# A change to a kernel

A Trainium2 kernel in raw Bass. Each change is traced through the code before it is run; then its result is given, and at the end why.

## The inputs

From the reference program:

~~~python
D_MODEL = 1024
BATCH = 1
SEQ = 256
DEPTH = 1
GRID_W = 64
CTX_LEN = 256
EPS = 1e-6
N_MOD = 6
SGU_WIDTH = 1024
SGU_CHUNK = 128
SGU_GROUPS = 8
SGU_GROUP_DIM = SGU_WIDTH // SGU_GROUPS
GLA_HEADS = 4
GLA_KEY_DIM = D_MODEL // 2
GLA_VAL_DIM = D_MODEL
GLA_HEAD_K = GLA_KEY_DIM // GLA_HEADS
GLA_HEAD_V = GLA_VAL_DIM // GLA_HEADS
GLA_RANK = 16
GLA_GATE_NORMALIZER = 16.0
GLA_CHUNK = 64
D_FF = 2816
CONV_K = 3
IN_SPLITS = (SGU_WIDTH, SGU_WIDTH, GLA_KEY_DIM, GLA_VAL_DIM, D_MODEL, D_MODEL, GLA_KEY_DIM, GLA_VAL_DIM, 2 * GLA_RANK)
D_IN = sum(IN_SPLITS)
OFF_KVG = sum(IN_SPLITS[:6])
DEPTH_2 = 2
N_MIXERS = 2
N_META = 16
GDN_HEADS = 8
GDN_HEAD_DIM = 128
GDN_WIDTH = GDN_HEADS * GDN_HEAD_DIM
GDN_CONV = 4
CHUNK = 64
META_PAD = (-N_META) % CHUNK
SC_WIDTH = D_MODEL
SC_CONV = 3
FFN_CONV = 3
N_LAYERS_A = (DEPTH_2 + 1) // 2
N_LAYERS_B = DEPTH_2 // 2
ALPHA = (2.0 * DEPTH_2) ** 0.25
BETA_INIT = (8.0 * DEPTH_2) ** -0.25
LN_EPS = 1e-5
RMS_EPS = 1e-6
L2_EPS = 1e-6
def setup_inputs(seed=0):
    out = dict(first_inputs(seed))
    for name, value in second_inputs(seed + 1).items():
        if name != "x":
            out[name + "_2"] = value
    return out
def setup_inputs(seed=0):
    import zlib
    import numpy as np
    out = dict(_drawn_inputs(seed))
    spreads = {}
    factors = {'c_ctx': 3.712,
     'b_ada': 4.296,
     'sgu_ln_g': 7.745,
     'sgu_ln_b': 64.0,
     'sgu_b': 3.903,
     'gla_b2': 8.0,
     'gla_norm_g': 4.202,
     'ffn_conv_b': 8.0,
     'a_norm_2': 22.965}
    for name, (base, spread) in spreads.items():
        noise = np.random.default_rng([zlib.crc32(name.encode()), seed]).standard_normal(out[name].shape)
        drawn = base * np.exp(spread * noise) if base else spread * noise
        out[name] = __import__('jax').numpy.asarray(drawn.astype(out[name].dtype))
    for name, factor in factors.items():
        out[name] = (out[name] * factor).astype(out[name].dtype)
    return out
~~~

## The kernel

This version passes the check below. Parts that the changes do not touch are left out, as marked.

~~~python
from contextlib import ExitStack
import numpy as np
import concourse.bass as bass
from concourse import mybir
F32 = mybir.dt.float32
F32R = mybir.dt.float32r
I32 = mybir.dt.int32
ALU = mybir.AluOpType
ACT = mybir.ActivationFunctionType
ds = bass.ds
P = 128
D = 1024
KD = D // P
N1 = 256
META = 16
N2 = META + N1
FF = 2816
KF = FF // P
# ... lines 19 to 24 left out
SLOTS = 4
UB = 8
CHUNKS = [(0, 16), (16, 128), (144, 128)]
# ... lines 28 to 43 left out
UNIT0, TILE0 = {}, {}
_u = _t = 0
for _name, _tiles, _units in LINEARS:
    UNIT0[_name], TILE0[_name] = _u, _t
# ... lines 48 to 56 left out
def bass_two_blocks(nc, a, out):
    ctx = ExitStack()
    with ctx:
        base = nc.sbuf_base + (-nc.sbuf_base) % 64
        where = [base]
        def at(name, shape, offset, dt=F32):
            return nc.alloc_sbuf_tensor_at(name, shape, dt, offset=offset)
# ... lines 64 to 71 left out
        w_hi = sb("w_hi", [P, SLOTS, UB, P], F32R)
        w_lo = sb("w_lo", [P, SLOTS, UB, P], F32R)
# ... lines 74 to 83 left out
        mod = sb("mod", [P, 2, 48])
# ... lines 85 to 88 left out
        gain = sb("gain", [P, 3, KD])
        eps6 = sb("eps6", [P, 2])
        part_sum = sb("part_sum", [P, N2])
# ... lines 92 to 100 left out
        rstd = sb("rstd", [P, 2 * N1])
# ... lines 102 to 104 left out
        sq = sb("sq", [P, KD, N2])
        arena = where[0]
# ... lines 107 to 158 left out
        ucv = at("ucv", [P, KD, N2], arena)
        row_move, row_sq, row_std, row_mean = (at(f"row_{n}", [P, N2], off + 8704 + 1088 * i)
                                               for i, n in enumerate(("move", "sq", "std", "mean")))
        cols = at("cols", [P, 4, 4], off + 8704 + 4352)
# ... lines 163 to 168 stand in the diff
        kr = at("kr", [P, HN, N2], arena)
        sz = at("sz", [P, HN, N2], arena)
        qr = at("qr", [P, HN, N2], arena + 8704)
        ksq = at("ksq", [P, HN, N2], area_s)
# ... lines 173 to 180 left out
        for c in (1, 2):
            o_ = arena + 17408 + 12288 * (c - 1)
            B = {n: at(f"{n}{c}", [P, HN, P], o_ + 4096 * i) for i, n in enumerate(("mt", "tt", "uu"))}
# ... lines 184 to 217 left out
        banks = [ctx.enter_context(nc.psum_tensor(f"bank{i}", [P, 512], F32)) for i in range(8)]
        def sems(names):
            return [sem(n) for n in names.split()]
        landed = [sem(f"landed{i}") for i in range(SLOTS)]
        hi_ready, lo_ready, unit_used, banks_free = sems("hi_ready lo_ready unit_used banks_free")
# ... lines 223 to 232 left out
        part_seq, sum_seq, sum_ready, warm, sq_seq, var_ready, mean_sq = sems("part_seq sum_seq sum_ready warm sq_seq var_ready mean_sq")
# ... lines 234 to 236 left out
        cols_ready, conv_scaled, val_scaled, rows_back, h_scaled = sems(
            "cols_ready conv_scaled val_scaled rows_back h_scaled")
        cx_scaled, v_ready, u_gated, tile_summed = sems("cx_scaled v_ready u_gated tile_summed")
        sq_ready, ms_ready, std_ready, mean_ready, cent_ready, normed = sems(
            "sq_ready ms_ready std_ready mean_ready cent_ready normed")
        split_hi, split_ready = sems("split_hi split_ready")
# ... lines 243 to 262 left out
        og01_ready, og01_hi, og2_ready = sems("og01_ready og01_hi og2_ready")
        stage_done = sem("stage_done")
        taken = {b: sem(f"bank{b}_taken") for b in (0, 1, 4, 5, 6, 7)}
        out_ready, stored = sems("out_ready stored")
# ... lines 267 to 273 stand in the diff
        half0 = (a_hi[:, :, 0:N1], a_lo[:, :, 0:N1])
        half1 = (a_hi[:, :, N1:], a_lo[:, :, N1:])
        def pair_bank(k):
            return banks[4 + k % 4][:, (k // 4) * N1:(k // 4 + 1) * N1]
        COLS0 = {"up1": 0, "b_cx": 2 * KF, "b_b": 2 * KF + 16, "up2": 2 * KF + 24}
# ... lines 279 to 282 left out
        def out_of(name):
            return TILE0[name] + TILES_OF[name] + 4
        GROUP0, GROUPS = UNIT0["w_v"] + SLOTS, 4
        reset = banks[6][:, :]
# ... lines 287 to 292 stand in the diff
            return (pair + 1) * TAPS[i] + (TAPS0[i] + TAPS[i] // 2 - 1)
        def banks_of(pair):
            return 2 * (pair % 4), 2 * (pair % 4) + 1
        def pairs(engine, first, last, step):
# ... lines 297 to 339 left out
        def _(sp):
            def small(dst, src, s):
                sp.dma_start(dst, src).then_inc(s, 16)
            def unit(src, s):
                sp.dma_start(w_raw[:, s], src).then_inc(landed[s], 16)
# ... lines 345 to 348 left out
            for j in range(4):
                if j >= 2:
                    sp.wait_ge(ada_done, j - 1)
                for half in range(2):
                    ks_ = slice(4 * half, 4 * half + 4)
                    sp.dma_start(adab[j % 2][:, ks_], a["w_ada_first"][j][:, ks_]).then_inc(ada_in[j % 2][half], 16)
# ... lines 355 to 366 left out
            def ada_rows(p):
                ring = ADA_RING[p]
                if ring in ADA_RING[:p]:
                    last = max(i for i in range(p) if ADA_RING[i] == ring)
                    sp.wait_ge(row_used, last + 1)
                sp.dma_start(adaw[ring][:], a["w_ada"][p].rearrange("p t d -> p (t d)").rearrange("p (t d) -> p t d", t=2)) \
                    .then_inc(row_in[ring], 16)
            u0 = 0
            for name, parts in STREAMS:
                if parts is None:
                    with sp.Fori(0, 2) as it:
                        for j in range(4):
                            for b, (k0, kn) in enumerate(DOWN_SPLIT):
                                n = 3 * j + b
                                sp.wait_ge(lo_ready, it * 12 + (u0 + n - 3))
                                unit_src = a[name][ds(it * 4 + j, 1), :, k0:k0 + kn] \
                                    .rearrange("o p k m -> (o p) k m")
# ... lines 384 to 389 stand in the diff
                        small(wba[:, :, 0:HN], a["w_ba"][:, :, HN:], gdn_in)
                        small(wba[:, :, 32:], a["w_ba"][:, :, 0:HN], gdn_in)
                        small(sel[:], a["sel"], gdn_in)
                        small(pick[:], a["pick"], gdn_in)
# ... lines 394 to 397 left out
                n = sum(TILES_OF[x_] for x_ in parts)
                first = 0
                if u0 == 0:
                    def slot_units(first_unit, last_unit):
                        for u in range(first_unit, last_unit):
                            sp.wait_ge(lo_ready, u - 3)
                            stream_unit(name, u, u % SLOTS)
                    def group_blocks(g):
                        u = GROUP0 + SLOTS * g
                        for j in range(4):
                            ks_ = slice(2 * j, 2 * j + 2)
                            sp.wait_ge(block_lo, 8 * (g - 1) + 2 * j + 2)
                            sp.dma_start(w_raw[:, :, ks_], a[name][u:u + SLOTS, :, ks_].rearrange("o p k m -> p o k m")) \
                                .then_inc(landed[j], 16)
                    sp.wait_ge(std_ready, 2)
                    sp.wait_ge(ada_done, 3)
# ... lines 414 to 423 left out
                    sp.wait_ge(ada_done, 4)
                    ada_rows(6)
                    sp.wait_ge(w2_clear, 1)
# ... lines 427 to 443 left out
                    sp.wait_ge(kd_ready, 2)
# ... lines 445 to 491 left out
        def _(pe):
# ... lines 493 to 501 left out
            def begin(cols, ops, split, tiles, beside=None):
                for k in range(KD):
                    pe.wait_ge(split_hi, 8 * split + k + 1)
                    for s in range(tiles):
                        tk = cols[s]
                        mm(banks[s][:, tk], w_hi[:, s, k], ops[0][:, k, tk], start=(k == 0), stop=False)
                        mm(banks[s][:, tk], w_lo[:, s, k], ops[0][:, k, tk], start=False, stop=False)
                    pe.wait_ge(split_ready, 8 * split + k + 1)
                    for s in range(tiles):
                        tk = cols[s]
                        ins = mm(banks[s][:, tk], w_hi[:, s, k], ops[1][:, k, tk], start=False, stop=(k == KD - 1))
                        if k == KD - 1:
                            ins.then_inc(unit_used, 1)
                    if beside is not None:
                        beside(k)
            def fill(n):
                for _ in range(n):
                    mm(banks[3][:, 0:P], ident[:], ident[:], start=True, stop=True)
            def lin(name, n, ops, split=None, its=None, tiles=None, beside=None, together=0, first=0):
                u0, t0 = UNIT0[name], TILE0[name]
                if together:
                    pe.wait_ge(lo_ready, u0 + together)
                    pe.wait_ge(banks_free, t0 + together)
                    begin([slice(first, n)] * together, ops, split, together, beside)
                    last = tiles[1] if tiles else SLOTS
                    if together < last:
                        lin(name, n, ops, tiles=(together, last), first=first)
                    if not tiles and its is None:
                        lin(name, n, ops, its=(1, TILES_OF[name] // 4), first=first)
                    return
                def tile(it, s):
                    pe.wait_ge(lo_ready, it * 4 + (u0 + s + 1))
                    pe.wait_ge(banks_free, it * 4 + (t0 + s + 1))
                    m = 0
                    for k in range(KD):
                        if s == 0 and split is not None:
                            pe.wait_ge(split_ready, 8 * split + k + 1)
                        for w_, x_ in ((w_hi, ops[0]), (w_hi, ops[1]), (w_lo, ops[0])):
                            ins = mm(banks[s][:, first:n], w_[:, s, k], x_[:, k, first:n], start=(m == 0), stop=(m == 3 * KD - 1))
                            m += 1
                    ins.then_inc(unit_used, 1)
                if tiles:
                    for t in range(*tiles):
                        tile(t // SLOTS, t % SLOTS)
                    return
                with pe.Fori(*(its or (0, TILES_OF[name] // 4))) as it:
                    for s in range(SLOTS):
                        tile(it, s)
            def up(i, n, ops, split, conv0=0, val0=0, norm=None):
                u0, t0 = UNIT0[f"up{i}"], TILE0[f"up{i}"]
                def tile(bank, s, split=None):
                    m = 0
                    tk = (slice(conv0, n), slice(val0, n))[s % 2]
                    for k in range(KD):
                        if split is not None:
                            pe.wait_ge(split_ready, 8 * split + k + 1)
                        for w_, x_ in ((w_hi, ops[0]), (w_hi, ops[1]), (w_lo, ops[0])):
                            ins = mm(banks[bank][:, tk], w_[:, s, k], x_[:, k, tk], start=(m == 0), stop=(m == 3 * KD - 1))
                            m += 1
                    ins.then_inc(unit_used, 1)
                def pair_of_tiles(pair, p, early=False):
                    conv, val = banks_of(p)
                    s = 2 * (p % 2)
                    pe.wait_ge(lo_ready, pair * 2 + (u0 + 1))
                    if not early:
                        pe.wait_ge(conv_seq, convolved(i, pair - 4))
                    tile(conv, s)
                    pe.wait_ge(lo_ready, pair * 2 + (u0 + 2))
                    if not early:
# ... lines 571 to 584 stand in the diff
                        if t < 6:
                            pe.wait_ge(banks_free, t0 + t - 3)
                        else:
                            pe.wait_ge(std_ready, norm + 1)
                        tile(t, t % SLOTS, split if t == 0 else None)
                        if t == 0:
                            statistics(norm)
                pairs(pe, 4, KF, pair_of_tiles)
            def down(i, n, its=(0, 2), first=0):
                name = f"down{i}"
                u0, t0 = UNIT0[name], TILE0[name]
                with pe.Fori(*its) as it:
                    for j in range(4):
                        pe.wait_ge(banks_free, it * 4 + (t0 + j + 1))
                        m = 0
                        for b, (k0, kn) in enumerate(DOWN_SPLIT):
                            s = (3 * j + b) % 4
                            pe.wait_ge(lo_ready, it * 12 + (u0 + 3 * j + b + 1))
                            for k in range(kn):
                                if j == 0:
                                    pe.wait_ge(g_ready, KF * i + k0 + k + 1)
                                for w_, x_ in ((w_hi, g_hi), (w_hi, g_lo), (w_lo, g_hi)):
                                    ins = mm(banks[j][:, first:n], w_[:, s, k], x_[:, k0 + k, first:n],
                                             start=(m == 0), stop=(m == 3 * KF - 1))
                                    m += 1
                            ins.then_inc(unit_used, 1)
            def claim_tile(i, name, t):
                if t < 4:
                    pe.wait_ge(banks_free, TILE0[name] + t + 1)
                elif t == 7:
                    pe.wait_ge(moved, i - LN0 + 1)
            def down_tiles(j, first, tiles):
                i, name = LN0 + 1, f"down{j}"
                u0 = UNIT0[name]
                for t in tiles:
                    claim_tile(i, name, t)
                    m = 0
                    for b, (k0, kn) in enumerate(DOWN_SPLIT):
                        s = (3 * t + b) % 4
                        pe.wait_ge(lo_ready, u0 + 3 * t + b + 1)
# ... lines 625 to 631 left out
                        ins.then_inc(unit_used, 1)
            def mixer_tiles(i, name, ops, first, tiles, split=None):
                u0 = UNIT0[name]
                for t in tiles:
                    s = t % SLOTS
                    pe.wait_ge(lo_ready, u0 + t + 1)
# ... lines 638 to 656 left out
            def b_cx_tiles():
                u0, t0 = UNIT0["b_cx"], TILE0["b_cx"]
# ... lines 659 to 671 left out
            def b_b_tiles():
                u0, t0 = UNIT0["b_b"], TILE0["b_b"]
# ... lines 674 to 685 left out
            def rms(i):
                pe.wait_ge(part_seq, 9 * (i - RMS_F) + 9)
                mm(banks[5][:, 0:N1], over_d, part_sum[:, 0:N1], start=True, stop=False)
                for t in (3, 7):
                    pe.wait_ge(sq_ready, 8 * i + t + 1)
                    ins = mm(banks[5][:, 0:N1], over_d, sq[:, t, 0:N1], start=False, stop=(t == 7))
                ins.then_inc(ms_ready, 1)
# ... lines 693 to 886 left out
            def output_squares():
                for b in range(2):
                    pe.wait_ge(banks_free, TILE0["oms"] + b + 1)
# ... lines 890 to 906 left out
            lin("w_u", N1, half0, tiles=(0, 1))
            keys(1, (2, 3))
            lin("w_u", N1, half0, tiles=(1, 4))
            states(1)
            lin("w_u", N1, half0, tiles=(4, 8))
            lin("w_r", N1, half0, tiles=(0, 4))
            spatial()
            lin("w_r", N1, half0, tiles=(4, 8))
            outputs()
            lin("w_ga", N1, half0)
            output_squares()
            lin("w_gb", N1, half0)
# ... lines 919 to 927 stand in the diff
                for b in BANKS[name]:
                    if TURN[name, b]:
                        pe.wait_ge(taken[b], TURN[name, b])
            def claimed(name, cols, rows):
                for (heads, dst), b in zip(heads_in(name, cols, rows), BANKS[name]):
# ... lines 933 to 938 left out
            def a_in(first, last):
                lin("a_in", N2, whole2, tiles=(first, last), first=Z0 if first >= 24 else 0)
# ... lines 941 to 945 left out
            def broadcast_g(c):
                c0, cn = CHUNKS[c]
                for heads, dst in claimed(f"g{c}", cn, cn):
                    for i in range(dst.shape[1]):
                        ins = mm(dst[:, i], sel[:, heads.start + i, 0:cn], tok[:, 1, c0:c0 + cn], start=True, stop=True)
                ins.then_inc(stage_done, 1)
            def products(name, c, src):
                c0, cn = CHUNKS[c]
# ... lines 954 to 959 left out
            def by_token(name, c, src):
                c0, cn = CHUNKS[c]
# ... lines 962 to 1243 left out
        def _(act):
# ... lines 1245 to 1249 left out
            def fn(out_, in_, f, **kw):
                return nc.scalar.activation(out_, in_, f, **kw)
            def round_unit(u, s):
                act.wait_ge(landed[s], u * 4 + 16 - 4 * s)
                fn(w_hi[:, s], w_raw[:, s], ACT.Copy).then_inc(hi_ready, 1)
            def lin(name, evac, its=None, after=None):
                u0 = UNIT0[name]
                with act.Fori(*(its or (0, TILES_OF[name] // 4))) as it:
                    for s in range(SLOTS):
                        act.wait_ge(unit_used, it * 4 + (u0 + s + 1))
                        if evac is not None:
                            evac(it * 4 + s, s)
                        round_unit(it * 4 + (u0 + s + 4), s)
                        if after is not None:
                            after(it * 4 + s)
# ... lines 1265 to 1282 left out
            def split(i, dst, src, ready, count, shift=None, first=0):
                for k in range(KD):
                    act.wait_ge(ready, count + k + 1)
                    if shift is None:
                        ins = fn(dst[:, k], src[:, k], ACT.Copy)
                    else:
                        ins = fn(dst[:, k, first:], src[:, k, first:], ACT.Identity, bias=shift(k))
                    ins.then_inc(split_hi, 1)
            def column(name, i):
                return pv[:, PV[name] + i:PV[name] + i + 1]
            def square_after(name):
                def after(t):
                    act.wait_ge(banks_free, t + (TILE0[name] + 5))
                    fn(sq[:, ds(t, 1), 0:N1], x[:, ds(t, 1)], ACT.Square).then_inc(sq_ready, 1)
                return after
            def root(i, n, e):
                act.wait_ge(ms_ready, i + 1)
                c0, c1, bank = {RMS_CTX: (N1, 0, 4), RMS_X: (0, N1, 4)}.get(i, (0, 0, 5))
# ... lines 1301 to 1313 left out
            def modulated(j):
                act.wait_ge(xr_ready, 2 * j + 2)
                for k in (2 * j, 2 * j + 1):
                    act.wait_ge(gain_ready, j + 1)
                    for jj, src in enumerate((xr, ctxt)):
                        ins = fn(a_hi[:, k, jj * N1:(jj + 1) * N1], src[:, k], ACT.Identity, scale=gain[:, jj, k:k + 1],
                                 bias=mod[:, jj, k:k + 1])
# ... lines 1321 to 1444 left out
            for n in range(2):
                fn(mv[:, n, 2:3], mv[:, n, 1:2], ACT.Sqrt, bias=eps6[:, 0:1]).then_inc(vs_std, 1)
# ... lines 1447 to 1456 left out
            for b in range(4):
                act.wait_ge(o_done, b + 1)
                fn(osq[:].rearrange("p h v t -> p (h v) t")[:, b::4], banks[4 + b][:, :].rearrange("p (k t) -> p k t", k=2),
                   ACT.Square).then_inc(osq_ready, 1)
            split(S_GU, half1[0], gu, gated, 0)
            lin("w_ga", lambda t, s: fn(ga[:, ds(t, 1)], banks[s][:, 0:N1].unsqueeze(1), ACT.Sigmoid).then_inc(banks_free, 1))
            for b in range(2):
                act.wait_ge(oms_done, b + 1)
                fn(orstd[:, 2 * b:2 * b + 2], banks[b][:, :].rearrange("p (h t) -> p h t", h=2), ACT.Sqrt,
                   bias=eps6[:, 0:1]).then_inc(ostd_ready, 1)
# ... lines 1467 to 1469 left out
            lin("w_gb", lambda t, s: fn(gb[:, ds(t, 1)], banks[s][:, 0:N1].unsqueeze(1), ACT.Sigmoid).then_inc(banks_free, 1))
            for k in range(KD):
                act.wait_ge(ob_ready, k % 4 + 1)
                if k >= 4:
                    act.wait_ge(split_ready, 8 * S_O + k - 3)
                fn(half0[0][:, k], pair_bank(k), ACT.Copy, scale=column("gla_norm_g", k)).then_inc(split_hi, 1)
            lin("w_br_a", None)
            def round_merged(t):
                act.wait_ge(merged, t + 1)
                fn(half1[0][:, t], pair_bank(t), ACT.Copy).then_inc(split_hi, 1)
            u0 = UNIT0["w_br_b"]
            for t in range(KD):
                act.wait_ge(unit_used, u0 + t + 1)
                if t:
                    round_merged(t - 1)
                if t == KD - 1:
# ... lines 1486 to 1506 stand in the diff
                def value(pair, p):
                    act.wait_ge(unit_used, pair * 2 + (u0 + 2))
                    round_unit(pair * 2 + (u0 + 5), 2 * (p % 2) + 1)
                def activate(pair, p):
                    act.wait_ge(conv_seq, convolved(i, pair) if p < KF - 1 else TAPS0[i] + TAPS[i] * KF)
                    fn(gbuf[:, p % 2, first:n], cbuf[:, p % 4, first:n], f).then_inc(act_done, 1)
                def step(pair, p):
# ... lines 1514 to 1521 stand in the diff
                pairs(act, 2, KF, step)
                round_g(KF - 2, KF - 2)
                activate(KF - 1, KF - 1)
                round_g(KF - 1, KF - 1)
            ffn(0, N1, ACT.Gelu, PV["conv1_w"] + 4 * KF, PV["conv1_b"])
            nc.scalar.preload_act_table(ACT.Sqrt)
            down(0, square_after("down0"))
# ... lines 1529 to 1532 left out
            split(S_H, whole2[0], h, normed, 8)
            u0, t0 = UNIT0["a_in"], TILE0["a_in"]
            def region(p):
                return ((kr, qr, vr)[p // HN])[:, p % HN]
            def tap3(p):
                act.wait_ge(unit_used, u0 + p + 1)
# ... lines 1539 to 1541 left out
                fn(region(p), banks[p % SLOTS][:, 0:N2], ACT.Copy, scale=pv[:, w:w + 1]).then_inc(conv_evac, 1)
            def gate(p):
                act.wait_ge(unit_used, u0 + p + 1)
                if p == 24:
                    act.wait_ge(stage_done, DONE["kt0"])
                    act.wait_ge(banks_free, t0 + 23 + 5)
                fn(sz[:, p - 24, Z0:], banks[p % SLOTS][:, Z0:N2], ACT.Silu).then_inc(banks_free, 1)
            def rounded(p):
                act.wait_ge(unit_used, u0 + p + 1)
                round_unit(u0 + p + 4, p % SLOTS)
            def activated(p):
                act.wait_ge(banks_free, t0 + p + 5)
                fn(region(p), region(p), ACT.Silu).then_inc(conv4_act, 1)
            def squared(p):
# ... lines 1556 to 1558 left out
                fn(ksq[:, p % HN], region(p), ACT.Square).then_inc(ksq_ready, 1)
# ... lines 1560 to 1767 left out
            def round_early(name, heads, ready, view=None):
# ... lines 1769 to 1772 left out
                fn(a3_hi[:, heads, Z0:N01], b[:, o_:o_ + n * (N01 - Z0)].rearrange("p (h t) -> p h t", h=n), ACT.Copy,
                   scale=a_norm).then_inc(og01_hi, 1)
# ... lines 1775 to 1798 left out
            def before_norm(i, name, units, split, late, shifts=None):
                j, u0, tk = i - LN0, UNIT0[name], slice(LN_FROM[i - LN0], N2)
                saved = [0]
                def rounds(t, first, last):
                    for u in range(u0 + units * t + first, u0 + units * t + last):
                        act.wait_ge(unit_used, u + 1)
                        round_unit(u + 4, u % SLOTS)
                def hi(t):
                    act.wait_ge(tile_ready, 8 * j + t + 1)
                    fn(a2_hi[:, t, tk], banks[t][:, tk], ACT.Copy, scale=gains_and_shifts(i)[:, t, 0:1]).then_inc(split_hi, 1)
                def squares(last):
                    for t in range(saved[0], min(saved[0] + 2, last)):
                        act.wait_ge(split_ready, 8 * split + t + 1)
# ... lines 1812 to 1814 left out
                        fn(banks[t][:, tk], banks[t][:, tk], ACT.Square).then_inc(sq_ready, 1)
# ... lines 1816 to 1825 left out
                fn(row_move[:, tk], banks[7][:, tk], ACT.Copy, scale=-4.0).then_inc(move_ready, 1)
# ... lines 1827 to 1837 left out
            def mean_rows(i):
                tk = slice(LN_FROM[i - LN0], N2)
                act.wait_ge(ms_ready, i + 1)
                fn(rstd[:, tk], banks[6][:, tk], ACT.Square).then_inc(mean_sq, 1)
                fn(row_mean[:, tk], banks[6][:, tk], ACT.Copy, scale=-1.0).then_inc(mean_out, 1)
# ... lines 1843 to 1849 left out
            def rows_to_banks(i, n):
                tk = slice(LN_FROM[n - LN0 + 1], N2)
                act.wait_ge(g_ready, KF * i + 20)
                fn(banks[6][:, tk], row_mean[:, tk], ACT.Copy, scale=-1.0)
                fn(banks[7][:, tk], row_std[:, tk], ACT.Copy).then_inc(rows_back, 1)
            def shift(i, t):
                frm = LN_FROM[i - LN0 + 1]
# ... lines 1857 to 1863 stand in the diff
                    fn(conv_d[:, p % 4:p % 4 + 1], b[:, N2 + 1:N2W], ACT.Copy, scale=taps_sum[:, i - 1, ds(pair, 1)])
                    fn(cols[:, p % 4, 0:1], b[:, N2:N2 + 1], ACT.Copy).then_inc(cols_ready, 1)
                    round_unit(pair * 2 + (u0 + 4), 2 * (p % 2))
                def centre(pair, p):
                    if p >= 4:
                        act.wait_ge(act_done, pair + (j0 - 3))
                    act.wait_ge(conv_scaled, pair * 2 + (q0 + 2))
                    fn(cbuf[:, p % 4, val0:N2], banks[banks_of(p)[0]][:, val0:N2], ACT.Identity,
                       scale=pv[:, ds(pair + w_center, 1)]).then_inc(centre_done, 1)
                def round_g(pair, p):
                    act.wait_ge(glu_done, pair + (j0 + 1))
                    fn(g_hi[:, ds(pair, 1), val0:N2], banks[banks_of(p)[1]][:, val0:N2].unsqueeze(1), ACT.Copy) \
                        .then_inc(g_rounded, 1)
                def value(pair, p):
                    act.wait_ge(unit_used, pair * 2 + (u0 + 2))
                    fn(cols[:, p % 4, 2:4], banks[banks_of(p)[1]][:, N2:N2W], ACT.Copy).then_inc(cols_ready, 1)
                    round_unit(pair * 2 + (u0 + 5), 2 * (p % 2) + 1)
                def activate(pair, p):
                    act.wait_ge(conv_seq, convolved(i, pair) if p < KF - 1 else TAPS0[i] + TAPS[i] * KF)
                    fn(gbuf[:, p % 2, val0:N2], cbuf[:, p % 4, val0:N2], ACT.Silu, bias=conv_d[:, p % 4:p % 4 + 1]) \
# ... lines 1884 to 1904 left out
            def square_shifted(i):
                for k in range(4):
                    act.wait_ge(cent_ready, k + 1)
                    first = LN_FROM[i - LN0]
                    fn(sq[:, k, first:], h[:, k, first:], ACT.Square).then_inc(sq_ready, 1)
            def square_h(name, first):
                def after(t):
                    act.wait_ge(banks_free, t + (TILE0[name] + 5))
                    fn(sq[:, ds(t, 1), first:], h[:, ds(t, 1), first:], ACT.Square).then_inc(sq_ready, 1)
                return after
            def deviation(i):
                act.wait_ge(mean_twice, 1)
                tk = slice(LN_FROM[i - LN0], N2)
                fn(rstd[:, tk], banks[6][:, tk], ACT.Square).then_inc(mean_sq, 1)
# ... lines 1919 to 1973 left out
        def _(dve):
# ... lines 1975 to 1996 left out
            def normalise(i, y, n, ops, of, shift, gain, src, by, first=0):
                for k in range(KD + 1):
                    if k < KD:
                        v.scalar_tensor_tensor(y[:, k, first:], src[:, k, first:], gain(k), by, ALU.mult, ALU.mult) \
                            .then_inc(normed, 1)
                    if k:
                        remainder(i, k - 1, ops, of[:, k - 1:k, first:], shift and shift(k - 1), first)
# ... lines 2004 to 2189 left out
            for b in range(4):
                dve.wait_ge(sgu_done, b + 1)
                bias = rows[:, 2].rearrange("p (k t) -> p k t", k=8)[:, b::4].unsqueeze(2).broadcast_to([P, 2, 2, P])
# ... lines 2193 to 2212 left out
            def begin_sum():
                v.memset(part_sum[:], 0.0).then_inc(part_seq, 1)
            def add_to_sum(q, t, s, src):
                if s < 3:
                    dve.wait_ge(part_seq, t + (9 * q + 1))
                    part = part_sum[:, 0:src.shape[-1]].unsqueeze(1)
                    v.tensor_tensor(part, part, src, ALU.add).then_inc(part_seq, 2 if s == 2 else 1)
            def lin(name, take):
                u0 = UNIT0[name]
                with dve.Fori(0, TILES_OF[name] // 4) as it:
                    for s in range(SLOTS):
                        dve.wait_ge(unit_used, it * 4 + (u0 + s + 1))
                        take(it * 4 + s, s)
            def down(name, take):
                u0 = UNIT0[name]
                with dve.Fori(0, 2) as it:
                    for j in range(4):
                        dve.wait_ge(unit_used, it * 12 + (u0 + 3 * j + 3))
                        take(it * 4 + j, j)
            for k in range(KD):
                dve.wait_ge(split_hi, 8 * S_O + k + 1)
                v.scalar_tensor_tensor(half0[1][:, k], pair_bank(k), col("gla_norm_g", k), half0[0][:, k].bitcast(F32),
                                       ALU.mult, ALU.subtract).then_inc(split_ready, 1)
            dve.wait_ge(split_ready, 8 * S_O + 8)
            u0 = UNIT0["w_br_a"]
            for t in range(KD):
                dve.wait_ge(unit_used, u0 + t + 1)
                v.tensor_tensor(pair_bank(t), banks[t % SLOTS][:, 0:N1], ga[:, t], ALU.mult).then_inc(banks_free, 1)
            u0, t0 = UNIT0["w_br_b"], TILE0["w_br_b"]
            for t in range(KD + 1):
                if t < KD:
                    dve.wait_ge(unit_used, u0 + t + 1)
                    v.tensor_tensor(gb[:, t], banks[t % SLOTS][:, 0:N1], gb[:, t], ALU.mult).then_inc(banks_free, 1)
                if t:
                    dve.wait_ge(split_hi, 8 * S_MERGED + t)
                    v.tensor_tensor(half1[1][:, t - 1], pair_bank(t - 1), half1[0][:, t - 1].bitcast(F32), ALU.subtract) \
                        .then_inc(split_ready, 1)
                if t < KD:
                    dve.wait_ge(banks_free, t0 + t + 5)
                    v.tensor_tensor(pair_bank(t), gb[:, t], pair_bank(t), ALU.add).then_inc(merged, 1)
            def residual(i, name, j):
                def take(t, s):
                    v.scalar_tensor_tensor(x[:, ds(t, 1)], banks[s][:, 0:N1].unsqueeze(1), mod[:, 0, ds(t + j * KD, 1)],
                                           x[:, ds(t, 1)], ALU.mult, ALU.add).then_inc(banks_free, 1)
                    if s < 3:
                        dve.wait_ge(sq_ready, t + (8 * i + 1))
# ... lines 2259 to 2268 stand in the diff
                link(v.tensor_tensor(taps_sum[:, i], pv[:, w0:w0 + KF], pv[:, w0 + KF:w0 + 2 * KF], ALU.add))
                v.tensor_tensor(taps_sum[:, i], taps_sum[:, i], pv[:, w0 + 2 * KF:w0 + 3 * KF], ALU.add)
            def ffn(i, n, taps, first=0):
                j0, half = KF * i, len(taps) // 2
                def tap(m, pair, p):
                    w, to, frm = taps[m]
                    dst = to(cbuf[:, p % 4, 0:n])
                    v.scalar_tensor_tensor(dst, frm(banks[banks_of(p)[0]][:, 0:n]), pv[:, ds(pair + w, 1)], dst,
                                           ALU.mult, ALU.add).then_inc(conv_seq, 1)
                def glu(pair, p):
                    dve.wait_ge(act_done, pair + (j0 + 1))
                    val = banks[banks_of(p)[1]][:, first:n]
                    v.tensor_tensor(val, gbuf[:, p % 2, first:n], val, ALU.mult).then_inc(glu_done, 1)
                def rest(pair, p):
                    dve.wait_ge(g_rounded, pair + (j0 + 1))
                    jj = ds(pair, 1)
                    v.tensor_tensor(g_lo[:, jj, first:n], banks[banks_of(p)[1]][:, first:n].unsqueeze(1),
                                    g_hi[:, jj, first:n].bitcast(F32), ALU.subtract).then_inc(g_ready, 1)
                def step(pair, p):
                    seq = first_half(i, pair - 1)
                    for m in range(half):
# ... lines 2290 to 2292 left out
                        if p < KF:
                            if m == 0:
                                dve.wait_ge(centre_done, pair + (j0 + 1))
# ... lines 2296 to 2317 left out
                dve.wait_ge(g_ready, j0 + KF)
# ... lines 2319 to 2328 left out
            hx = h[:, :, META:]
# ... lines 2330 to 2335 left out
            t0 = TILE0["a_in"]
# ... lines 2337 to 2572 left out
            def outputs(name, i, c, squares):
                c0, cn = CHUNKS[c]
# ... lines 2575 to 2606 left out
            def scaled(src, heads, tk):
# ... lines 2608 to 2649 left out
            def add_to_h(i, name, units):
                j, u0, t0 = i - LN0, UNIT0[name], TILE0[name]
# ... lines 2652 to 2721 left out
            def after(n):
                dve.wait_ge(dve_seq, n)
            def before_norm(i, name, units, split, late):
                j, u0, t0, first = i - LN0, UNIT0[name], TILE0[name], LN_FROM[i - LN0]
# ... lines 2726 to 2797 left out
            def statistics(i):
# ... lines 2799 to 2801 left out
                link(v.scalar_tensor_tensor(var, var, 1e-5, rstd[:, tk], ALU.add, ALU.subtract))
# ... lines 2803 to 2809 left out
            def h_less_mean(i, k):
                nk = slice(LN_FROM[i - LN0 + 1], N2)
                return mark(v.tensor_tensor(h[:, k, nk], h[:, k, nk], banks[6][:, nk], ALU.subtract))
            def h_times_std(i, k, n):
                nk = slice(LN_FROM[i - LN0 + 1], N2)
                after(n)
                v.scalar_tensor_tensor(h[:, k, nk], banks[7][:, nk], gains_and_shifts(i)[:, k, 0:1], h[:, k, nk],
                                       ALU.mult, ALU.mult).then_inc(h_scaled, 1)
            def normed_h(i, n):
                dve.wait_ge(rows_back, n)
                marks = [h_less_mean(i, k) for k in range(KD)]
# ... lines 2821 to 2827 stand in the diff
                    return banks[banks_of(p)[1]][:, val0:N2]
                def conv_mean(pair, p):
                    dve.wait_ge(cols_ready, pair * 2 + (c0 + 1))
                    less_mean(conv_of(p), cols[:, p % 4, 0:1]).then_inc(conv_scaled, 1)
                def conv_std(pair, p):
                    dve.wait_ge(conv_scaled, pair * 2 + (q0 + 1))
                    times_std(conv_of(p)).then_inc(conv_scaled, 1)
                def val_mean(pair, p):
                    dve.wait_ge(cols_ready, pair * 2 + (c0 + 2))
                    less_mean(val_of(p), cols[:, p % 4, 2:3]).then_inc(val_scaled, 1)
                def val_std(pair, p):
                    dve.wait_ge(val_scaled, pair * 2 + (q0 + 1))
                    times_std(val_of(p)).then_inc(val_scaled, 1)
                def tap(m, pair, p):
                    w, to, frm = taps[m]
                    dst = to(cbuf[:, p % 4, 0:N2])
                    v.scalar_tensor_tensor(dst, frm(banks[banks_of(p)[0]][:, 0:N2]), pv[:, ds(pair + w, 1)], dst,
                                           ALU.mult, ALU.add).then_inc(conv_seq, 1)
                def first_tap(pair, p):
                    dve.wait_ge(centre_done, pair + (j0 + 1))
# ... lines 2848 to 2851 left out
                def glu(pair, p):
                    dve.wait_ge(val_scaled, pair * 2 + (q0 + 2))
                    dve.wait_ge(act_done, pair + (j0 + 1))
                    v.scalar_tensor_tensor(val_of(p), val_of(p), cols[:, p % 4, 3:4], gbuf[:, p % 2, val0:N2],
                                           ALU.add, ALU.mult).then_inc(glu_done, 1)
                def rest(pair, p):
                    dve.wait_ge(g_rounded, pair + (j0 + 1))
                    jj = ds(pair, 1)
                    v.tensor_tensor(g_lo[:, jj, val0:N2], val_of(p).unsqueeze(1), g_hi[:, jj, val0:N2].bitcast(F32),
                                    ALU.subtract).then_inc(g_ready, 1)
# ... lines 2862 to 2896 left out
            c0, u_done = COLS0["b_cx"], {}
# ... lines 2898 to 2935 left out
            c0 = COLS0["b_b"]
# ... lines 2937 to 2977 left out
    pair = [t for j in range(KF) for t in (j, KF + j)]
# ... lines 2979 to 3038 left out
~~~

## The check

Each version is built for the chip and then run in the instruction-level simulator with its race detector on. The run must end, and the outputs must be finite and agree with the reference within bounds. A version can fail by a data race, a semaphore race, a deadlock, NaN or inf, wrong values, a read of memory that it has not written, or a refusal by the build. The simulator fills memory that was never written with NaN and refuses most reads of bytes that still belong to an earlier tile.

## Change 1, to the kernel above

~~~diff
--- before.py
+++ after.py
@@ -163,6 +163,8 @@
         conv_d = at("conv_d", [P, 4], off + 8704 + 4352 + 64)
         u_hi = at("u_hi", [P, KD, N2], arena + 8704, F32R)
         u_lo = at("u_lo", [P, KD, N2], arena + 17408, F32R)
+        n_hi = at("n_hi", [P, KD, N1 + 2], arena + 61440, F32R)
+        n_lo = at("n_lo", [P, KD, N1 + 2], arena + 69696, F32R)
         N2W = N2 + 2
         a2_hi = at("a2_hi", [P, KD, N2W], area_a, F32R)
         a2_lo = at("a2_lo", [P, KD, N2W], area_a + 8768, F32R)
@@ -267,7 +269,7 @@
         RMS_CTX, RMS_X, RMS_F, RMS_END, LN0 = 0, 1, 2, 3, 4
         LN_SUMS = 18
         LN_FROM = (Z0, B1, B2, B3)
-        S_X, S_GU, S_O, S_MERGED, S_F, S_H, S_ON, S_LN0, S_LN1, S_U, S_LN2 = range(11)
+        S_X, S_GU, S_O, S_MERGED, S_N, S_F, S_H, S_ON, S_LN0, S_LN1, S_U, S_LN2 = range(12)
         whole = (a_hi, a_lo)
         whole2 = (a2_hi[:, :, 0:N2], a2_lo[:, :, 0:N2])
         wide2 = (a2_hi, a2_lo)
@@ -287,6 +289,10 @@
         whole_chunks = [banks[7][:, 0:8 * HG].rearrange("p (h c) -> p h c", h=HG), dec[:, 1]]
         TAPS = [8, 2, 2]
         TAPS0 = [0, 8 * KF, 10 * KF]
+        def scaled_before(i):
+            return 2 * KF * (i - 1) + 2
+        def normed_in(k):
+            return banks[6 + k % 2][:, 0:N1]
         def first_half(i, pair):
             return (2 * pair + 1) * (TAPS[i] // 2) + TAPS0[i]
         def convolved(i, pair):
@@ -384,6 +390,7 @@
                                 sp.dma_start(w_raw[:, n % 4, 0:kn], unit_src).then_inc(landed[n % 4], 16)
                     if name == "down0":
                         sp.wait_ge(split_ready, 8 * S_F + 8)
+                        sp.wait_ge(unit_used, UNIT0["up0"] + 2)
                         small(h[:, :, 0:META], a["meta"], h_in)
                         small(levels[:], a["levels"], gdn_in)
                         sp.wait_ge(wba_clear, 1)
@@ -571,14 +578,35 @@
                         pe.wait_ge(g_ready, pair + (KF * i - 3))
                     tile(val, s + 1)
                 if norm is None:
-                    pe.wait_ge(lo_ready, u0 + 3)
-                    pe.wait_ge(banks_free, t0 + 3)
-                    begin([slice(conv0, n), slice(val0, n), slice(conv0, n)], ops, split, 3)
-                    pe.wait_ge(lo_ready, u0 + 4)
-                    pe.wait_ge(banks_free, t0 + 4)
-                    tile(3, 3)
-                    for p in range(2, 4):
-                        pair_of_tiles(p, p, True)
+                    for t in range(2):
+                        pe.wait_ge(lo_ready, u0 + t + 1)
+                        pe.wait_ge(banks_free, t0 + t + 1)
+                        for k in range(KD):
+                            if t == 0 and k == KD - 1:
+                                rms(RMS_F)
+                            if t == 0:
+                                pe.wait_ge(split_ready, 8 * S_N + k + 1)
+                            for m, (w_, x_) in enumerate(((w_hi, n_hi), (w_hi, n_lo), (w_lo, n_hi))):
+                                ins = mm(banks[t][:, 0:N1 + 2], w_[:, t, k], x_[:, k], start=(k == 0 and m == 0),
+                                         stop=(k == KD - 1 and m == 2))
+                        ins.then_inc(unit_used, 1)
+                    for k in range(KD):
+                        pe.wait_ge(split_hi, 8 * split + k + 1)
+                        for t in range(2, 5):
+                            if k == 0:
+                                pe.wait_ge(lo_ready, u0 + t + 1)
+                                if t < 4:
+                                    pe.wait_ge(banks_free, t0 + t + 1)
+                            mm(banks[t][:, 0:n], w_hi[:, t % SLOTS, k], ops[0][:, k], start=(k == 0), stop=False)
+                            mm(banks[t][:, 0:n], w_lo[:, t % SLOTS, k], ops[0][:, k], start=False, stop=False)
+                        pe.wait_ge(split_ready, 8 * split + k + 1)
+                        for t in range(2, 5):
+                            ins = mm(banks[t][:, 0:n], w_hi[:, t % SLOTS, k], ops[1][:, k], start=False, stop=(k == KD - 1))
+                            if k == KD - 1:
+                                ins.then_inc(unit_used, 1)
+                    pe.wait_ge(lo_ready, u0 + 6)
+                    tile(5, 1)
+                    pair_of_tiles(3, 3, True)
                 else:
                     for t in range(8):
                         pe.wait_ge(lo_ready, u0 + t + 1)
@@ -919,9 +947,7 @@
             lin("w_br_a", N1, half1, S_GU)
             lin("w_br_b", N1, half0, S_O)
             lin("w_o", N1, half1, S_MERGED)
-            rms(RMS_F)
-            fill(12)
-            up(0, N1, half0, S_F)
+            up(0, N1, half1, S_F)
             down(0, N1)
             rms(RMS_END)
             def claim(name):
@@ -1486,21 +1512,37 @@
                     round_merged(t)
                 round_unit(u0 + t + 4, t % SLOTS)
             nc.scalar.preload_act_table(ACT.Sqrt)
-            lin("w_o", None, after=square_after("w_o"))
+            fn(n_hi[:, :, N1:], mod[:, 0, 24:32].unsqueeze(2).broadcast_to([P, KD, 2]), ACT.Copy)
+            def square_and_scale(t):
+                act.wait_ge(banks_free, t + (TILE0["w_o"] + 5))
+                fn(sq[:, ds(t, 1), 0:N1], x[:, ds(t, 1)], ACT.Square).then_inc(sq_ready, 1)
+                fn(n_hi[:, ds(t, 1), 0:N1], x[:, ds(t, 1)], ACT.Copy, scale=gain[:, 2, ds(t, 1)]).then_inc(split_hi, 1)
+            lin("w_o", None, after=square_and_scale)
             root(RMS_F, N1, 0)
-            split(S_F, half0[0], h[:, :, 0:N1], normed, 0, lambda k: mod[:, 0, 24 + k:25 + k])
+            act.wait_ge(unit_used, UNIT0["up0"] + 1)
+            round_unit(UNIT0["up0"] + 4, 0)
+            for k in range(KD):
+                act.wait_ge(normed, k + 1)
+                fn(half1[0][:, k], normed_in(k), ACT.Identity, bias=mod[:, 0, 24 + k:25 + k]).then_inc(split_hi, 1)
+                if k == 2:
+                    act.wait_ge(unit_used, UNIT0["up0"] + 2)
+                    round_unit(UNIT0["up0"] + 5, 1)
             def ffn(i, n, f, w_center, bias, first=0):
                 u0, j0 = UNIT0[f"up{i}"], KF * i
                 nc.scalar.preload_act_table(f)
                 def centre(pair, p):
-                    act.wait_ge(unit_used, pair * 2 + (u0 + 1))
+                    if p:
+                        act.wait_ge(unit_used, pair * 2 + (u0 + 1))
+                    else:
+                        act.wait_ge(conv_scaled, 2)
                     if p >= 4:
                         act.wait_ge(act_done, pair + (j0 - 3))
                     kw = {"scale": pv[:, ds(pair + w_center, 1)]}
                     if bias is not None:
                         kw["bias"] = pv[:, ds(pair + bias, 1)]
                     fn(cbuf[:, p % 4, first:n], banks[banks_of(p)[0]][:, first:n], ACT.Identity, **kw).then_inc(centre_done, 1)
-                    round_unit(pair * 2 + (u0 + 4), 2 * (p % 2))
+                    if p:
+                        round_unit(pair * 2 + (u0 + 4), 2 * (p % 2))
                 def round_g(pair, p):
                     act.wait_ge(glu_done, pair + (j0 + 1))
                     fn(g_hi[:, ds(pair, 1), first:n], banks[banks_of(p)[1]][:, first:n].unsqueeze(1), ACT.Copy).then_inc(g_rounded, 1)
@@ -1514,8 +1556,8 @@
                     centre(pair, p)
                     if p >= 2:
                         round_g(pair - 2, p - 2)
-                    value(pair, p)
                     if p >= 1:
+                        value(pair, p)
                         activate(pair - 1, p - 1)
                 for p in range(2):
                     step(p, p)
@@ -1857,7 +1899,7 @@
                 act.wait_ge(h_scaled, 8 * (i - LN0) + t + 1)
                 fn(h[:, t, frm:], h[:, t, frm:], ACT.Identity, bias=gains_and_shifts(i)[:, t, 1:2]).then_inc(shifted, 1)
             def ffn_normed(i, norm, conv0, val0, w_center):
-                u0, j0, q0 = UNIT0[f"up{i}"], KF * i, 2 * KF * (i - 1)
+                u0, j0, q0 = UNIT0[f"up{i}"], KF * i, scaled_before(i)
                 def columns(pair, p):
                     act.wait_ge(unit_used, pair * 2 + (u0 + 1))
                     b = banks[banks_of(p)[0]]
@@ -2259,10 +2301,49 @@
                         add_to_sum(i - RMS_F, t, s, sq[:, ds(t, 1), 0:N1])
                 begin_sum()
                 return take
-            hx = h[:, :, 0:N1]
-            lin("w_o", residual(RMS_F, "w_o", 2))
+            def scaled_rest(t):
+                dve.wait_ge(split_hi, 8 * S_N + t + 1)
+                v.scalar_tensor_tensor(n_lo[:, t, 0:N1], x[:, t], gain[:, 2, t:t + 1], n_hi[:, t, 0:N1].bitcast(F32),
+                                       ALU.mult, ALU.subtract).then_inc(split_ready, 1)
+            u0 = UNIT0["w_o"]
+            grown = banks[4][:, 0:N1]
+            dve.wait_ge(split_ready, 8 * S_MERGED + KD)
+            v.memset(grown, 0.0).then_inc(part_seq, 1)
+            for t in range(KD):
+                dve.wait_ge(unit_used, u0 + t + 1)
+                v.scalar_tensor_tensor(x[:, t], banks[t % SLOTS][:, 0:N1], mod[:, 0, t + 16:t + 17], x[:, t],
+                                       ALU.mult, ALU.add).then_inc(banks_free, 1)
+                if t == 1:
+                    dve.wait_ge(split_hi, 8 * S_N + 1)
+                    v.tensor_tensor(n_lo[:, :, N1:], mod[:, 0, 24:32].unsqueeze(2).broadcast_to([P, KD, 2]),
+                                    n_hi[:, :, N1:].bitcast(F32), ALU.subtract)
+                if t:
+                    scaled_rest(t - 1)
+                if t % 4 < 3:
+                    dve.wait_ge(sq_ready, 8 * RMS_F + t + 1)
+                    dve.wait_ge(part_seq, t + 1)
+                    v.tensor_tensor(part_sum[:, 0:N1] if t == KD - 2 else grown, grown, sq[:, t, 0:N1], ALU.add) \
+                        .then_inc(part_seq, 2 if t % 4 == 2 else 1)
+            scaled_rest(KD - 1)
             inverse(RMS_F, N1)
-            normalise(S_F, hx, N1, half0, hx, lambda k: mod[:, 0, 24 + k:25 + k], lambda k: gain[:, 2, k:k + 1], x, rstd[:, 0:N1])
+            for k in range(KD + 1):
+                if k < KD:
+                    if k > 1:
+                        dve.wait_ge(split_ready, 8 * S_F + k - 1)
+                    v.scalar_tensor_tensor(normed_in(k), x[:, k], gain[:, 2, k:k + 1], rstd[:, 0:N1], ALU.mult, ALU.mult) \
+                        .then_inc(normed, 1)
+                if k:
+                    dve.wait_ge(split_hi, 8 * S_F + k)
+                    v.scalar_tensor_tensor(half1[1][:, k - 1], normed_in(k - 1), mod[:, 0, 23 + k:24 + k],
+                                           half1[0][:, k - 1].bitcast(F32), ALU.add, ALU.subtract).then_inc(split_ready, 1)
+            for t, scaled in enumerate((conv_scaled, val_scaled)):
+                dve.wait_ge(unit_used, UNIT0["up0"] + t + 1)
+                tile = banks[t][:, 0:N1]
+                v.tensor_tensor(tile, tile, rstd[:, 0:N1], ALU.mult).then_inc(scaled, 1)
+                v.tensor_copy(cols[:, t, 0:1], banks[t][:, N1:N1 + 1])
+                dve.wait_ge(scaled, 1)
+                v.tensor_scalar(tile, tile, cols[:, t, 0:1], None, ALU.add).then_inc(scaled, 1)
+            dve.wait_ge(val_scaled, 2)
             v.memset(wba[:], 0.0).then_inc(wba_clear, 1)
             for i in range(2):
                 w0 = PV["conv2_w"] + 3 * KF * i
@@ -2821,7 +2902,7 @@
                 for k in range(KD):
                     h_times_std(i, k, marks[k])
             def ffn_normed(i, norm, taps, conv0, val0):
-                j0, q0, c0 = KF * i, 2 * KF * (i - 1), COLS0[f"up{i}"]
+                j0, q0, c0 = KF * i, scaled_before(i), COLS0[f"up{i}"]
                 def conv_of(p):
                     return banks[banks_of(p)[0]][:, conv0:N2]
                 def val_of(p):
~~~

### Trace

1. The hunks in order:
- `n_hi`, `n_lo`: `[P, 8, 258]` F32R at `arena + 61440` and `+ 69696`.
- `S_N` is inserted and later split numbers rise by one.
- Helpers `scaled_before` and `normed_in` (banks 6 and 7, 256 columns).
- SP: the down0 side loads also wait on `unit_used`.
- PE `up`, first form: tiles 0 and 1 on the unnormalised operand, 258 columns; tiles 2 to 4 together; tile 5; pair 3. `rms(RMS_F)` moves inside tile 0.
- PE: `rms`/`fill` are removed and `up(0)` reads `half1`.
- ACT: tail columns of `n_hi`, `square_and_scale`, two early `round_unit` calls, and a split from PSUM.
- ACT `ffn`: pair 0 waits on `conv_scaled` and skips its roundings.
- ACT and DVE `ffn_normed`: `q0` comes from `scaled_before`.
- DVE: unrolled `w_o`, sum in bank 4, `scaled_rest`, new normalise loop, and the correction of tiles 0 and 1 through `cols`.

2. Addresses: 8 × 258 × 4 = 8256 bytes. `n_hi` spans 61440 to 69696 and `n_lo` 69696 to 77952, adjacent without overlap. Neighbouring tenants at those offsets lie partly in left-out lines. SP adds `sp.wait_ge(unit_used, UNIT0["up0"] + 2)`, which is after both readers of `n_hi`/`n_lo`.

3. Split counters. ACT issues S_MERGED (3), then S_N (4), then S_F (5), eight increments each. `scaled_rest(t)` waits `split_hi` 32 + t + 1 and raises `split_ready` to the same value. The last, t = 7, gives 40. S_F then waits from 41. Both producers are in order, so every printed count agrees.

4. Could `part_seq` miss its total? The memset gives 1. Trips t = 0, 1, 2 wait for 1, 2, 3 and leave 2, 3, 5; t = 4, 5, 6 wait for 5, 6, 7 and leave 6, 7, 9. `rms` waits for 9, and t = 6 writes `part_sum[:, 0:N1]`. The next sum's memset makes 10, as its first wait expects.

5. Does `grown` in bank 4 collide? Its earlier tenants are `pair_bank(0)` and `pair_bank(4)`. `dve.wait_ge(split_ready, 8 * S_MERGED + KD)` comes after the ACT reads of both through `split_hi`. PE touches bank 4 next at tile 4, behind `split_hi` 41, which follows `normed`, hence the whole sum. Closed.

6. Can PE tile 0 deadlock with `rms` inside it? Trips k = 0 to 6 need `split_ready` 33 to 39, from `scaled_rest(0..6)`. Those need only `w_o` tiles, already issued by PE. At k = 7, `rms` needs `sq_ready` and `part_seq`, both from the same `w_o` loop. `scaled_rest(7)` runs before `inverse`. Bank 5 holds the mean square, while tile 0 writes bank 0. No cycle is printed.

7. Bank use in the normalise loop: k = 0 writes bank 6 and k = 1 bank 7; k = 2 waits `split_ready` 41, after both the ACT and DVE reads of trip 0. The remainder for k - 1 waits `split_hi` 40 + k, which implies `normed` k. A DVE write to one bank sits beside an ACT read of the other. `half1` is overwritten only after the `w_o` matmuls, since `root` needs `ms_ready` from a later matmul. Closed.

8. Weights: unit up0 + 4 goes to slot 0 after `unit_used` up0 + 1, and unit up0 + 5 to slot 1 after up0 + 2. In `ffn`, p = 0 skips both roundings and p = 1 rounds up0 + 6 and up0 + 7. No unit is doubled or lost. PE tile 5 waits `lo_ready` up0 + 6.

9. Tail columns: ACT writes `n_hi[:, :, N1:]` ahead of the first S_N increment on its FIFO queue. DVE waits `split_hi` 33 before reading it, then writes the `n_lo` tail ahead of `scaled_rest(0)`, whose increment gates PE.

10. The correction, t = 0. DVE issues:
`v.tensor_tensor(tile, tile, rstd[:, 0:N1], ALU.mult).then_inc(scaled, 1)`
`v.tensor_copy(cols[:, t, 0:1], banks[t][:, N1:N1 + 1])`
`dve.wait_ge(scaled, 1)`
`v.tensor_scalar(tile, tile, cols[:, t, 0:1], None, ALU.add).then_inc(scaled, 1)`
Column 256 carries the product of the shift with the weight tile, and `tensor_scalar` takes it as a pointer scalar. What orders the copy's write of `cols[:, 0, 0:1]` before that read? The copy carries no `then_inc`. The only wait between them is for `scaled` 1, raised by the multiply issued before the copy. It therefore covers `tile` but not `cols`.

11. Does queue order close it? The Trainium skill's VectorE page says the DRAIN does not make a same-engine read-after-write safe, and that a `[P,1]` result used as the very next op's scalar operand is read stale without a semaphore. The wait is a sequencer step and no other Vector instruction lies between. Once the multiply completes, it can pass while the copy is in flight. Nothing closes the pair.

12. The same pair recurs at t = 1 with `val_scaled` and `cols[:, 1, 0:1]`. Elsewhere the kernel guards such pairs, by `cols_ready` in `conv_mean` and by `link(...)` on `taps_sum`.

13. Downstream counts: `conv_scaled` and `val_scaled` each end at 2. `scaled_before(1)` is 2 and `scaled_before(2)` is 2·KF + 2, so the offset is consistent. ACT's pair-0 centre waits `conv_scaled` 2, and DVE waits `val_scaled` 2 before going on.

14. Ranking: the unordered write and read of `cols` exists on every schedule, twice, and the race detector sees both accesses on one engine without a covering wait. Stale values would be the consequence on the chip, but the race is met first. The counters, banks and operand kinds checked above give no earlier failure. The forecast is a data race on `cols`.

Verdict before the run: it fails with a data race (chance of passing: 7 in 100).

### Result

The version failed with a data race.

~~~text
RaceCondition: Single-core race (core 0)
READ(cols_135) without proper synchronization with prior op WRITE(cols_135) which is DVE instruction #325, but this READ is only synchronized with DVE instructions through #324.
Prior Instruction I-12855 : DVE TensorCopy out=[dt.float32@cols_135_set:[[16, 128], [1, 1]]] in=[dt.float32@bank0_set+256:[[512, 128], [1, 1]]] 
Current Instruction I-12857 : DVE TensorScalarPtr wait:S[conv_scaled]>=1 out=[dt.float32@bank0_set:[[512, 128], [1, 256]]] in=[dt.float32@bank0_set:[[512, 128], [1, 256]], dt.float32@cols_135_set:[[16, 128], [1, 1]]] op0=AluOpType.add reverse0=False op1=AluOpType.bypass reverse1=False apply_transpose=False is_tensor_scalar_addr=False is_scalar_tensor_tensor=False is_tensor_tensor_scan=False negate_second_output=False  update:S[conv_scaled]++1
~~~

## Trying a fix

Steps 10 to 12 already found this: `TensorCopy`, DVE #325, writes `cols_135` from `bank0_set+256`, while I-12857 waits only for `conv_scaled` 1, which the multiply #324 raises. The wait must cover the copy too. Issuing the copy ahead of the multiply does that in both trips, with no count changed.

~~~diff
--- before.py
+++ after.py
@@ -2340,6 +2340,6 @@
                 dve.wait_ge(unit_used, UNIT0["up0"] + t + 1)
                 tile = banks[t][:, 0:N1]
+                v.tensor_copy(cols[:, t, 0:1], banks[t][:, N1:N1 + 1])
                 v.tensor_tensor(tile, tile, rstd[:, 0:N1], ALU.mult).then_inc(scaled, 1)
-                v.tensor_copy(cols[:, t, 0:1], banks[t][:, N1:N1 + 1])
                 dve.wait_ge(scaled, 1)
                 v.tensor_scalar(tile, tile, cols[:, t, 0:1], None, ALU.add).then_inc(scaled, 1)
~~~

The multiply becomes the later instruction of the two, so the wait on its increment covers both `cols` and `tile`. The copy reads column 256 and the multiply writes columns 0 to 255, so the swap adds no conflict. Both still follow the `unit_used` wait, and `conv_scaled` and `val_scaled` still end at 2. The remaining risk is a later fault that this race hid, in `ffn` or in left-out lines. Chance of passing: 82 in 100.

The patched version passed the check.

The run confirms that the race on `cols` is gone and that no later fault was hidden behind it; the patched version was not run on a chip. The patch cures the fault: the awaited increment now stands behind the copy in both trips. It adds no wait and changes no count, so it gives up no part of the change. The printed code shows no further place to mend.

## Why change 1 failed

The deciding rule comes from the message: a wait for a compute instruction's increment covers that instruction and the compute ahead of it on the same engine, not a later one on the same engine. Before the change nothing needed this order: `up(0)` read the normalised operand, and no column was copied for it.

A chip would likely be harmed (not run). The Trainium skill's VectorE page measured a `[P,1]` `tensor_reduce` result, used as the next op's scalar operand with no semaphore between, as stale in every trial. Here a wait stands between, but it does not cover the copy.

The trace in hindsight. The forecast was right, by the true cause. Steps 10 and 11 decided it, and both hold. The recount gives `split_hi` and `split_ready` 33 to 40 for S_N and 41 onward for S_F, `part_seq` 9 before `rms`, and `scaled_before(1)` = 2.

The pass of the patched version settles, for the simulator, the doubts on bank 4, banks 6 and 7, `rms` inside tile 0 and the arena offsets; step 2 left the last partly to unprinted lines. The second instance in step 12, with `val_scaled`, was not reached by the failing run; it follows from the same loop, and the patched version removes it too.

To carry over. When an added compute instruction writes what a later instruction on the same engine reads, check that an explicit drain stands between them, or that a wait before the reader is for an increment raised by that instruction, by a later compute instruction on its queue, or by something else ordered after its completion. An increment raised by an earlier instruction does not cover the write.
